# A change to a kernel

A Trainium2 kernel in raw Bass. Each change is traced through the code before it is run; then its result is given, and at the end why.

## The inputs

From the reference program:

~~~python
D_MODEL = 1024
BATCH = 1
SEQ = 256
DEPTH = 1
N_META = 16
S5_GROUP = 16
S5_GROUPS = 32
S5_WIDTH = S5_GROUP * S5_GROUPS
S5_STATE = 64
DT_MIN = 0.001
DT_MAX = 0.1
HG_HEADS = 4
HG_HEAD_DIM = 128
HG_WIDTH = HG_HEADS * HG_HEAD_DIM
CHUNK = 64
N_BRANCH = 2
IN_WIDTH = S5_WIDTH + 4 * HG_WIDTH + N_BRANCH * D_MODEL
IN_SPLITS = (S5_WIDTH, S5_WIDTH + HG_WIDTH, S5_WIDTH + 2 * HG_WIDTH,
             S5_WIDTH + 3 * HG_WIDTH, S5_WIDTH + 4 * HG_WIDTH)
N_EXPERTS = 32
TOP_K = 4
D_EXPERT = D_MODEL
SWIGLU_ALPHA = 1.702
SWIGLU_LIMIT = 7.0
MOE_BLOCK = 256
EPS = 1e-6
kernel_name = "hybrid_s5_hgrn2_moe_meta"
~~~

The reference program's inputs, by name, type and shape:

~~~text
x: float32 [1, 256, 1024]
meta_tokens: float32 [16, 1024]
norm1_gain: float32 [1, 1024]
w_in: float32 [1, 1024, 4608]
s5_lambda_re: float32 [1, 32, 64]
s5_lambda_im: float32 [1, 32, 64]
s5_log_dt: float32 [1, 32]
s5_b_re: float32 [1, 32, 64, 16]
s5_b_im: float32 [1, 32, 64, 16]
s5_c_re: float32 [1, 32, 16, 64]
s5_c_im: float32 [1, 32, 16, 64]
s5_d: float32 [1, 32, 16]
s5_w_glu: float32 [1, 512, 512]
hgrn_lb_logits: float32 [2, 512]
hgrn_norm_gain: float32 [1, 512]
w_branch_s5: float32 [1, 512, 1024]
w_branch_hgrn: float32 [1, 512, 1024]
w_out: float32 [1, 1024, 1024]
norm2_gain: float32 [1, 1024]
w_router: float32 [1, 1024, 32]
b_router: float32 [1, 32]
w_gate_up: float32 [1, 32, 1024, 2048]
b_gate_up: float32 [1, 32, 2048]
w_down: float32 [1, 32, 1024, 1024]
b_down: float32 [1, 32, 1024]
final_norm_gain: float32 [1024]
~~~

## The kernel

This version passes the check below. Parts that the changes do not touch are left out, as marked.

~~~python
from contextlib import ExitStack
import numpy as np
import concourse.bass as bass
from concourse import mybir
F32 = mybir.dt.float32
I32 = mybir.dt.int32
U32 = mybir.dt.uint32
ALU = mybir.AluOpType
ACT = mybir.ActivationFunctionType
AX = mybir.AxisListType.X
P = 128
META, SEQ = 16, 256
TOK = META + SEQ
D = 1024
KD = D // P
# ... lines 16 to 20 left out
TT = SEQ // P
E = 32
TOPK = 4
SLOTS = 64
EXTRA = 20
ITEMS = E + EXTRA
UP, DOWN = 4, 2
PIECES = UP + DOWN
# ... lines 29 to 35 stand in the diff
LEVELS = [64, 32, 16, 8, 4, 2, 1]
MAGIC = 1.5 * 2.0 ** 23
TWO_PI = 6.2831850
# ... lines 39 to 42 left out
C_IS = C_IE + E
C_GC = C_IS + SLOTS
# ... lines 45 to 48 left out
def shape_constants():
# ... lines 50 to 60 left out
    c[:, C_IS:C_IS + SLOTS] = np.arange(SLOTS)
# ... lines 62 to 68 left out
def build(nc, a, out):
    with ExitStack() as ctx:
        def sb(name, shape, dt=F32):
            return ctx.enter_context(nc.sbuf_tensor(name, shape, dt))
        def sem(name):
            return ctx.enter_context(nc.semaphore(name))
        ringf = sb("ring", [P, RING * PC])
        cst = sb("cst", [P, C_ALL])
# ... lines 77 to 85 stand in the diff
        zero_c = sb("zero_c", [P, 4])
        rout = sb("rout", [P, 1400])
        ix = sb("ix", [P, TT, 8], U32)
        idx = sb("idx", [1, ITEMS + 4], I32)
        def at(t, lo, *dims):
            n = int(np.prod(dims))
            v = t[:, lo:lo + n]
            if len(dims) == 1:
                return v
            names = "abcd"[:len(dims)]
            return v.rearrange("p (%s) -> p %s" % (" ".join(names), " ".join(names)),
                               **{k: d for k, d in zip(names, dims)})
        gatesf, w_mix = mixed[:, 0:2 * KD * SEQ], mixed[:, 2 * KD * SEQ:14336]
        gates = gatesf.rearrange("p (a b) -> p a b", a=2 * KD)
        BEYOND = 6144
        def home(place, n=1):
            if HOME[place] < RING:
                return ringf[:, HOME[place] * PC:(HOME[place] + n) * PC]
            lo = BEYOND + (HOME[place] - RING) * PC
            return mixed[:, lo:lo + n * PC]
# ... lines 106 to 109 left out
        iota_s = cst[:, C_IS:C_IS + SLOTS]
        L0 = 6 * PC
        xnT = at(ringf, L0, KD, TOK)
        uT = at(ringf, L0 + 2176, KW, TOK)
        v_m = ringf[0:META, L0 + 3264:L0 + 3264 + W5]
        L1 = 7 * PC
        v_a = at(ringf, L1, TT, W5)
        ogT = at(ringf, L1 + 1024, KW, SEQ)
        blk = at(ringf, L1 + 2048, 4, 4, P)
        win = [at(ringf, s * 4096, KD, 512) for s in range(2)]
        qT = at(ringf, 2 * PC, KW, SEQ)
        kT = at(ringf, 2 * PC + 1024, KW, TOK)
# ... lines 122 to 127 stand in the diff
        NT = TOK
        work = [at(ringf, B0 + i * NT, NT) for i in range(17)]
        turns, rnd, frac = work[0:2], work[2:4], work[4:6]
# ... lines 131 to 142 left out
        xsq = [at(ringf, H0 + 4096, D), at(ringf, H0 + 1536, D)]
        xs = [at(ringf, H0 + 4096, D), at(ringf, H0 + 5120, D)]
# ... lines 145 to 162 left out
        dec = [at(ringf, M0 + 4672, 1024), at(ringf, 2 * PC + 3072, 1024)]
        tmpl = at(rout, 512, 8, 64)
        khTm = rout[0:META, 0:W5]
# ... lines 166 to 195 stand in the diff
        lg, ex, mask = ([rout[:, 64 * j + 32 * t:64 * j + 32 * t + E] for t in range(TT)] for j in range(3))
        mx = [rout[:, 320 + 8 * t:328 + 8 * t] for t in range(TT)]
        nmx = [rout[:, 336 + t:337 + t] for t in range(TT)]
        den = [rout[:, 338 + t:339 + t] for t in range(TT)]
        ixf = [rout[:, 340 + 4 * t:344 + 4 * t] for t in range(TT)]
# ... lines 201 to 210 left out
        islot = at(rout, 1152, TT, ITEMS + 2)
        iwt = at(rout, 1264, TT, ITEMS + 2)
        slot, wt = ([table[:, t, 0:E] for t in range(TT)] for table in (islot, iwt))
        s = {}
        for n in """consts xload0 xload1 meta rows ident_in gain1_in gain1_turned gain1_ready s5rows bload cload glu_w branch5_w branchh_w out_w expert_rows
                    router_w router_b lastgain win0 win0_rest win1 out_stored
                    ones_set u_moved xs_ready turned_x xnT_ready turned_m
                    rows_turned s5rows_turned s5cols_ready s5r_exp s5r_ang s5r_sin s5r_v
                    bz_ready b_turned b_laid c_turned c_laid
                    proj proj_free bu bu_free ph rounded sines xs5 ysum
                    gelu_in gelu_sig g5_ready glu_mm glu_sig q_sig og_sig logf
# ... lines 222 to 228 stand in the diff
                    ct_mm ct_ready ysl_ready comb0 comb1 piece_used w_last xgs_ready xg_turned
                    grow_in down_bias
                    acol dch ach w_gate w_up ohb_ready h_turned hT_ready w_pickw var_in root_out""".split():
            s[n] = sem(n)
        landed = [sem(f"landed{i}") for i in range(PLACES)]
        x_d = a["x"].rearrange("b (t p) d -> p (b t) d", p=P)
        win_d = a["w_in"].rearrange("l (k p) n -> p (l k) n", p=P)
        gu_d = a["w_gate_up"].rearrange("l e (i p u j) n -> p (l e i) u (j n)", i=UP // 2, p=P, u=2)
        gu2_d = a["w_gate_up"].rearrange("l e (i p j) n -> p (l e i) (j n)", i=UP // 2, p=P)
        dn_d = a["w_down"].rearrange("l e (p i q) n -> p (l e) i (q n)", i=DOWN, p=P)
        dn2_d = a["w_down"].rearrange("l e (p q) n -> p (l e) (q n)", p=P)
        GROUPS = [0, 2, 1, 3, 4, 5, 6, 7, 8]
        NG = len(GROUPS)
        V_GROUP = 3
        SUM_PARTS = (NG, 0)
# ... lines 244 to 251 stand in the diff
            else:
# ... lines 253 to 259 stand in the diff
        LAST_ALONE = ALONE - UP - PIECES
# ... lines 261 to 267 stand in the diff
                return q * (16 * ROUND * PIECES // PLACES) + turns
# ... lines 269 to 275 stand in the diff
        @block.sync
        def _(sp):
            for t in range(TT):
                sp.dma_start(x[:, t, :], x_d[:, t, :]).then_inc(s["xload%d" % t], 16)
            for n in range(NG):
# ... lines 281 to 295 left out
                    sp.dma_start(w_glu, a["s5_w_glu"].rearrange("l (k p) n -> p (l k) n", p=P)).then_inc(s["glu_w"], 16)
                if n == 4:
                    sp.dma_start(w_b5, a["w_branch_s5"].rearrange("l (k p) n -> p (l k) n", p=P)).then_inc(s["branch5_w"], 16)
# ... lines 299 to 332 stand in the diff
            def load_more(q, lo, hi, last=False):
                e = None
                for r in range(lo, hi):
                    if e is None or r % PIECES == 0:
                        e = sp.value_load(idx[0:1, bass.ds(q * ROUND + r // PIECES, 1)], min_val=0, max_val=E - 1)
                    if not in_pair(r) or (last and r >= LAST_ALONE):
                        sp.wait_ge(s["piece_used"], q * (ROUND * PIECES) + (r - PLACES + 1))
                        load_piece(sp, e, r)
                    elif r % 2 == 0:
                        sp.wait_ge(s["piece_used"], q * (ROUND * PIECES) + (r - PLACES + 2))
                        load_pair(sp, e, r)
            last_round = sp.value_load(idx[0:1, ITEMS + 3:ITEMS + 4], min_val=(E - HEAD) // ROUND - 1, max_val=(ITEMS - HEAD) // ROUND - 1)
            with sp.Fori(1, last_round) as q:
# ... lines 346 to 358 stand in the diff
            nc.gpsimd.memset(ones[:, :], 1.0).then_inc(s["ones_set"], 1)
            pr = lambda n, k: a[n].rearrange("l (k p) -> (l k) p", p=P)
            pool.dma_start(xm[:, :], a["meta_tokens"]).then_inc(s["meta"], 16)
            pool.dma_start(prow[0:8, :], pr("norm2_gain", 8)).then_inc(s["rows"], 16)
            pool.dma_start(prow[8:16, :], pr("hgrn_lb_logits", 8)).then_inc(s["rows"], 16)
            pool.dma_start(prow[16:20, :], pr("hgrn_norm_gain", 4)).then_inc(s["rows"], 16)
            pool.dma_start(grow[:, :], a["norm2_gain"].rearrange("l (i c) -> (l i) c", c=4 * P)).then_inc(s["grow_in"], 16)
            pool.dma_start(prow[20:24, :], a["s5_d"].rearrange("l (k g) h -> (l k) (g h)", k=4)).then_inc(s["rows"], 16)
# ... lines 367 to 373 left out
        def _(act):
            n_ach = [0]
            def link(ins):
                n_ach[0] += 1
                ins.then_inc(s["ach"], 1)
                act.wait_ge(s["ach"], n_ach[0])
            def f(o, i, fn, **k):
                return nc.scalar.activation(o, i, fn, **k)
            act.dma_start(small[0:ST, 0:2], a["s5_log_dt"].rearrange("l (i g) -> (l i) g", g=2)).then_inc(s["s5rows"], 16)
            act.dma_start(cst[:, 0:P], a["shape_consts"][:, 0:P]).then_inc(s["ident_in"], 16)
            act.dma_start(grow1[:, :], a["norm1_gain"].rearrange("l (k p) -> (l k) p", p=P)).then_inc(s["gain1_in"], 16)
# ... lines 385 to 389 left out
            def mean_root(v, n):
                return f(v, v, ACT.Sqrt, scale=1.0 / D, bias=zero_c[0:n, 2:3])
            nc.scalar.preload_act_table(ACT.Sqrt)
            act.wait_ge(s["var_in"], 1)
            mean_root(small[:, 4:5], P).then_inc(s["root_out"], 1)
            act.wait_ge(s["xload1"], 16)
            link(f(xsq[1], x[:, 1, :], ACT.Square, accum_out=small[:, 5:6]))
            mean_root(small[:, 5:6], P).then_inc(s["root_out"], 1)
            act.wait_ge(s["meta"], 16)
            link(f(xmn, xm[:, :], ACT.Square, accum_out=small[0:META, 8:9]))
            mean_root(small[0:META, 8:9], META).then_inc(s["root_out"], 1)
            act.wait_ge(s["s5rows"], 48)
            f(s5r[:, 2, :].rearrange("p (g n) -> p g n", g=2), small[0:ST, 0:2].unsqueeze(2).to_broadcast([ST, 2, 64]), ACT.Exp)\
# ... lines 403 to 405 left out
            for k in range(4, KD):
                last = f(xnT[:, k, META + P:META + 2 * P], ps[3][:, (k - 4) * P:(k - 3) * P], ACT.Identity, scale=gain1[:, k:k + 1])
# ... lines 408 to 411 left out
            f(s5w[:, 6, :], s5c[:, 1, :], ACT.Sin, scale=TWO_PI).then_inc(s["s5r_sin"], 1)
            f(s5w[:, 7, :], s5c[:, 1, :], ACT.Sin, scale=TWO_PI / 2).then_inc(s["s5r_sin"], 1)
            def turns_of(i):
                if i >= 2:
                    act.wait_ge(s["rounded"], i - 1)
                link(f(turns[i % 2], steps, ACT.Identity, scale=s5c[:, 1, i:i + 1]))
                f(rnd[i % 2], turns[i % 2], ACT.Identity, bias=zero_c[:, 3:4]).then_inc(s["ph"], 1)
            def sines_of(i):
# ... lines 420 to 426 left out
                f(cosT[i % 2], absf, ACT.Sin, scale=-TWO_PI, bias=zero_c[:, 1:2]).then_inc(s["sines"], 1)
            n_proj = [0]
            def proj_copy(dst, rows=P):
# ... lines 430 to 432 left out
                f(dst, ps[n % 2][0:rows, 0:dst.free_size()], ACT.Copy).then_inc(s["proj_free"], 1)
# ... lines 434 to 450 left out
            for c in range(2):
                for g in range(2):
                    last = f(cz[:, c, :, g * 64:(g + 1) * 64], cn[:, c], ACT.Identity,
                             scale=cst[:, C_GC + 2 * c + g:C_GC + 2 * c + g + 1])
            last.then_inc(s["c_ready"], 1)
            next_proj()
            for i in range(ST):
# ... lines 458 to 468 left out
                if i == 0:
                    act.wait_ge(s["c_turned"], 1)
                    for c in range(2):
                        last = f(blk[:, 2 + c, :, :], ps[6 + c][:, :].rearrange("p (a n) -> p a n", a=4), ACT.Copy)
# ... lines 473 to 475 left out
                if i == ST - 2:
                    act.wait_ge(s["acol"], 1)
                    link(f(small[:, 20:24], small[:, 16:20], ACT.Sigmoid, scale=-1.0))
                    f(small[:, 24:28], small[:, 20:24], ACT.Identity, scale=-1.0, bias=ones[:, 0:1])
                    link(f(kT, kT, ACT.Sigmoid))
                    for h in range(HEADS):
                        last = f(kT[:, h, :], kT[:, h, :], ACT.Identity, scale=small[:, 24 + h:25 + h], bias=small[:, 20 + h:21 + h])
# ... lines 483 to 486 left out
            f(kc.rearrange("p (a n) -> p a n", a=KW), kT[:, :, META:TOK], ACT.Identity, scale=-1.0, bias=ones[:, 0:1])
            act.wait_ge(s["logf"], 1)
            f(kT[:, :, 0:META], kT[:, :, 0:META], ACT.Identity, scale=-1.0, bias=ones[:, 0:1]).then_inc(s["kc_ready"], 1)
# ... lines 490 to 499 left out
            f(yt, yt, ACT.Sigmoid, scale=GELU_C).then_inc(s["gelu_sig"], 1)
# ... lines 501 to 522 left out
            for b in range(2):
                act.wait_ge(s["ms_mm"], b + 1)
                f(oms[:, 512 * b:512 * b + 512], ps[6 + b][:, :], ACT.Sqrt, scale=1.0 / P, bias=zero_c[:, 2:3])\
                    .then_inc(s["rms_out"], 1)
            def lay_sum(n, t, lo, hi, bank):
# ... lines 528 to 553 stand in the diff
            combine_parts(0)
            def one_item(w):
                act.wait_ge(s["gate_in"], w + 1)
                f(sgm, gt, ACT.Sigmoid, scale=1.702).then_inc(s["gate_sg"], 1)
                lay_gathered(w + 1, 2)
                combine_parts(w + 1)
                act.wait_ge(s["piece_used"], (w + 1) * PIECES)
                f(ysl, ps[2][:, :], ACT.Copy).then_inc(s["ysl_ready"], 1)
# ... lines 562 to 569 left out
            f(sgm, gt, ACT.Sigmoid, scale=1.702).then_inc(s["gate_sg"], 1)
            combine_parts(n_items)
            act.wait_ge(s["piece_used"], n_items * PIECES)
            f(ysl, ps[2][:, :], ACT.Copy).then_inc(s["ysl_ready"], 1)
            nc.scalar.preload_act_table(ACT.Sqrt)
            for t in range(TT):
                act.wait_ge(s[("comb0", "comb1")[t]], n_items + 1)
                link(f(squares, banks[3 - t][:, :], ACT.Square, accum_out=small[:, 40 + t:41 + t]))
                f(small[:, 40 + t:41 + t], small[:, 40 + t:41 + t], ACT.Sqrt, scale=1.0 / D, bias=zero_c[:, 2:3])\
                    .then_inc(s["root_out"], 1)
        @block.tensor
        def _(pe):
            def mm(o, l, r, start, stop):
                return nc.tensor.matmul(o, l, r, start=start, stop=stop, skip_group_check=True)
            def tr(o, i, n=P):
                return nc.tensor.transpose(o, i, ident[0:n, 0:n])
            def keep_warm(n, bank=2):
                for _ in range(n):
                    mm(ps[bank][:, 0:P], ones[:, :], ones[:, :], True, True)
# ... lines 589 to 592 left out
            tr(ps[6][:, 0:8], grow1[:, :], 8).then_inc(s["gain1_turned"], 1)
            for t in range(TT):
                pe.wait_ge(s["xs_ready"], t + 1)
                for k in range(KD):
                    last = tr(ps[2 * t + k // 4][:, (k % 4) * P:(k % 4 + 1) * P], xs[t][:, k * P:(k + 1) * P])
# ... lines 598 to 600 left out
            for k in range(KD):
                last = tr(ps[5][:, k * META:(k + 1) * META], xmn[:, k * P:(k + 1) * P], META)
# ... lines 603 to 605 left out
            for j in range(3):
                last = tr(ps[4][:, j * ST:(j + 1) * ST], s5r[:, j, :], ST)
# ... lines 608 to 610 left out
            def proj_tile(n, m):
                q = n_proj[0]
                n_proj[0] += 1
                if (n, m) == SUM_PARTS:
                    pe.wait_ge(s["proj_free"], PROJ.index((V_GROUP, 2)) + 1)
                    mm(ps[q % 2][0:META, :], cst[:, C_SEL:C_SEL + META], v_parts, True, True).then_inc(s["proj"], 1)
# ... lines 617 to 624 left out
                for k in range(KD):
# ... lines 626 to 628 left out
                    elif g == V_GROUP:
                        lo, hi = ((META, META + P), (META + P, TOK))[m]
                        last = mm(ps[q % 2][0:hi - lo, :], xnT[:, k, lo:hi], win[n % 2][:, k, :], k == 0, k == KD - 1)
                    else:
                        lo = 0 if g in (0, 2) else META
# ... lines 634 to 663 left out
            pe.wait_ge(s["rows"], 64)
# ... lines 665 to 719 left out
            def glu(b):
                for m in (2 * b, 2 * b + 1):
                    for k in range(KW):
                        last = mm(ps[6 + b][:, (m % 2) * SEQ:(m % 2 + 1) * SEQ], w_glu[:, k, m * P:(m + 1) * P], g5[:, k, :],
# ... lines 724 to 740 left out
            for h in range(HEADS):
                hs = slice(h * P, (h + 1) * P)
                mm(ps[6][:, hs], khTm[:, hs], v_m[:, hs], h == 0, h == 3)
            for h in range(HEADS):
                hs = slice(h * P, (h + 1) * P)
                last = mm(ps[7][:, hs], khT[:, h, :], v_a[:, 0, hs], h == 0, h == 3)
# ... lines 747 to 752 left out
            for h in range(HEADS):
                for c in range(TT):
                    j = 2 * h + c
                    o = ps[4 + j // 4][:, (j % 4) * P:(j % 4 + 1) * P]
                    mm(o, (st0, st1)[c][:, h, :], qe[:, j * P:(j + 1) * P], j % 4 == 0, False)
                    last = mm(o, v_a[:, c, h * P:(h + 1) * P], stot[:, j, :], False, j % 4 == 3)
            last.then_inc(s["o_mm"], 1)
            def branch(br, m):
                w, y = ((w_b5, y5), (w_bh, yh))[br]
                b, j = m // 2, m % 2
                for k in range(KW):
                    last = mm(ps[4 * br + b][:, j * SEQ:(j + 1) * SEQ], w[:, k, m * P:(m + 1) * P], y[:, k, :],
# ... lines 765 to 773 left out
            for b in range(2):
                mm(ps[6 + b][:, :], ones[:, :], o2[:, 512 * b:512 * b + 512], True, True).then_inc(s["ms_mm"], 1)
            for m in range(2, KD):
# ... lines 777 to 779 left out
            for m in range(KD):
                branch(1, m)
            def times_w_out(t, lo, hi, bank):
# ... lines 783 to 789 stand in the diff
                for k in range(lo, hi):
                    last = tr(ps[bank][:, (k - lo) * P:(k - lo + 1) * P], x[:, t, k * P:(k + 1) * P])
                last.then_inc(s["sum_turned"], 1)
            def logits(t, lo, hi, ready):
                pe.wait_ge(s["sumT_ready"], ready)
                for k in range(lo, hi):
                    last = mm(ps[(1, 5)[t]][:, 0:E], sumT[:, k, t * P:(t + 1) * P], wrt[:, k, :], k == 0, k == KD - 1)
                return last
            def add_bias(b):
                for h in range(2):
                    rows = slice(E * (2 * b + h), E * (2 * b + h + 1))
                    last = mm(ps[b][SLOTS * h:SLOTS * (h + 1), :], ohb[rows, :], bgu[rows, :], True, False)
# ... lines 802 to 811 stand in the diff
            times_w_out(1, 0, 512, 2)
            turn_sum(2, 0, 4, 8, 5)
            times_w_out(1, 512, 768, 3)
            pe.wait_ge(s["wrt_ready"], 1)
            logits(0, 0, 8, 2).then_inc(s["logit_mm"], 1)
# ... lines 817 to 821 left out
            logits(1, 2, 4, 3)
            pe.wait_ge(s["mask_ready"], 1)
            mm(ps[1][:, 64:64 + E], tri, mask[0], True, True).then_inc(s["rank_mm"], 1)
# ... lines 825 to 831 stand in the diff
            mm(ps[5][:, 64:64 + E], tri, mask[1], True, False)
            mm(ps[5][:, 64:64 + E], ones[:, :], mask[0], False, True).then_inc(s["rank_mm"], 1)
            for t in range(TT):
                last = mm(ps[3][0:E, 0:1], mask[t], ones[:, 0:1], t == 0, t == TT - 1)
            last.then_inc(s["rank_mm"], 1)
            pe.wait_ge(s["expert_rows"], 64)
# ... lines 838 to 844 stand in the diff
                pe.wait_ge(s["cnt_ready"], 1)
                pe.wait_ge(s["ysl_ready"], 2)
                mm(ps[2][0:E, 0:1], tri[0:E, 0:E], cx, True, True)
                mm(ps[2][0:1, 1:2], ones[0:E, 0:1], cx, True, True).then_inc(s["start_mm"], 1)
            def slots_in_rows():
                pe.wait_ge(s["slot_ready"], 1)
                pe.wait_ge(s["count_ready"], 1)
                for t in range(TT):
                    tr(ps[2][0:E, t * P:(t + 1) * P], slot[t])
                    last = tr(ps[2][0:E, (2 + t) * P:(3 + t) * P], wt[t])
                last.then_inc(s["tr_mm"], 1)
            def further_items():
# ... lines 857 to 859 left out
                for t in range(TT):
                    o = ps[2][:, P * t:P * (t + 1)]
                    mm(o[:, 0:EXTRA], slT[:, t * P:(t + 1) * P], further, True, False)
                    mm(o[:, 0:EXTRA], neg, ohc, False, True)
                    mm(o[:, 64:64 + EXTRA], wtT[:, t * P:(t + 1) * P], further, True, True)
                mm(ps[2][0:1, 2 * P:2 * P + EXTRA], cst[0:E, C_PI:C_PI + 1], further, True, True).then_inc(s["item_mm"], 1)
            def gather(w, bank):
# ... lines 867 to 879 stand in the diff
                for t in range(TT):
                    last = tr(ps[3][:, t * P:(t + 1) * P], pickw[:, t, :, :].rearrange("p a b -> p (a b)"))
                last.then_inc(s["ct_mm"], 1)
            def add_last(w, first=False):
                pe.wait_ge(s["ct_ready"], w + 1)
                pe.wait_ge(s["ysl_ready"], w + 1)
                for t, sm in ((0, "comb0"), (1, "comb1")):
                    for b in range(2):
# ... lines 888 to 894 stand in the diff
                w = m if q is None else pe.snap(q * ROUND + m)
                last_item = last_round and m == HEAD + ROUND - 1
# ... lines 897 to 906 stand in the diff
                    add_bias(0)
                    add_bias(1).then_inc(s["ohb_used"], 1)
                for i in range(UP):
                    piece = place(i).rearrange("p (j b c h x) -> p j b h c x", j=2, b=2, h=2, x=8)
                    for j in range(2):
                        for b in range(2):
                            for h in range(2):
                                last = mm(ps[b][SLOTS * h:SLOTS * (h + 1), :], xgT[:, i % 2, j, i // 2, :], piece[:, j, b, h, :, :],
                                          False, i == UP - 1 and j == 1)
                    last.then_inc(s["piece_used"], 1)
                    if q is None and i == 1 and m >= HEAD + ROUND - 4:
# ... lines 918 to 922 left out
                    if q is None and m == 2 and i == 0:
# ... lines 924 to 931 left out
                for c in range(4):
                    last = tr(ps[3][:, c * P:(c + 1) * P], up.rearrange("p (c q) -> p q c", q=4)[:, c, :])
                last.then_inc(s["h_turned"], 1)
                if not last_item:
                    turn_gathered(on(w + 1), 1)
                pe.wait_ge(s["hT_ready"], w + 1)
                for i in range(DOWN):
                    piece = place(UP + i)
                    for c in range(4):
                        for h in range(2):
                            last = mm(ps[2][SLOTS * h:SLOTS * (h + 1), :], hT[:, c, i, :],
                                      piece[:, c * D + 512 * h:c * D + 512 * h + 512], i == 0 and c == 0, i == DOWN - 1 and c == 3)
                    last.then_inc(s["piece_used"], 1)
                    if i == 0:
                        turn_last(on(w + 2))
            for m in range(HEAD + ROUND):
                item(m)
            pe.wait_ge(s["count_ready"], 1)
            n_rounds = pe.value_load(idx[0:1, ITEMS + 2:ITEMS + 3], min_val=(E - HEAD) // ROUND, max_val=(ITEMS - HEAD) // ROUND)
            last_round = pe.value_load(idx[0:1, ITEMS + 3:ITEMS + 4], min_val=(E - HEAD) // ROUND - 1, max_val=(ITEMS - HEAD) // ROUND - 1)
            with pe.Fori(1, last_round) as q:
                for m in range(HEAD, HEAD + ROUND):
                    item(m, q)
            for m in range(HEAD, HEAD + ROUND):
                item(m, last_round, True)
            add_last(n_rounds * ROUND + HEAD)
        @block.vector
        def _(dve):
            n_dch = [0]
            V = nc.vector
            def link(ins):
                n_dch[0] += 1
                ins.then_inc(s["dch"], 1)
                dve.wait_ge(s["dch"], n_dch[0])
            def tt(o, i0, i1, op):
                return V.tensor_tensor(out=o, in0=i0, in1=i1, op=op)
            def ts(o, i, s1, s2, op0, op1=None):
                return V.tensor_scalar(o, i, s1, s2, op0, op1) if op1 is not None else V.tensor_scalar(o, i, s1, None, op0)
            def stt(o, i0, sc, i1, op0, op1):
                return V.scalar_tensor_tensor(out=o, in0=i0, scalar=sc, in1=i1, op0=op0, op1=op1)
            def wide(col, n):
                return col.unsqueeze(2).to_broadcast([col.shape[0], col.shape[1], n])
            MU, AD, SU = ALU.mult, ALU.add, ALU.subtract
# ... lines 975 to 987 left out
            V.tensor_tensor_reduce(xsq[0], x[:, 0, :], x[:, 0, :], 1.0, 0.0, MU, AD, small[:, 4:5]).then_inc(s["var_in"], 1)
            scaled(1, small[:, 4:5], small[:, 6:7], xs[0], x[:, 0, :]).then_inc(s["xs_ready"], 1)
# ... lines 990 to 992 left out
            scaled(2, small[:, 5:6], small[:, 7:8], xs[1], x[:, 1, :]).then_inc(s["xs_ready"], 1)
            lay_turned(0, 0)
            scaled(3, small[0:META, 8:9], small[0:META, 9:10], xmn, xm).then_inc(s["xm_ready"], 1)
# ... lines 996 to 1015 left out
            ts(turn, turn, -0.5, None, ALU.max).then_inc(s["s5r_ang"], 1)
# ... lines 1017 to 1044 left out
            def fraction(i):
# ... lines 1046 to 1048 left out
                stt(frac[i % 2], rnd[i % 2], MAGIC, turns[i % 2], SU, SU).then_inc(s["rounded"], 1)
# ... lines 1050 to 1067 left out
            tt(small[:, 16:20], pcol[:, 20:24], pcol[:, 16:20], SU).then_inc(s["acol"], 1)
# ... lines 1069 to 1074 left out
            for i in range(ST):
# ... lines 1076 to 1107 left out
                tt(xim[i % 8], rot[1][:, z], rot[3][:, z], AD).then_inc(s["xs5"], 1)
# ... lines 1109 to 1176 left out
            for h in range(HEADS):
                last = stt(ogT[:, h, :], ogT[:, h, :], pcol[:, 24 + h:25 + h], osg[:, h, :], MU, MU)
# ... lines 1179 to 1207 left out
            for h in range(HEADS):
                last = stt(st1[:, h, :], st0[:, h, :], eb[:, h * SEQ + P - 1:h * SEQ + P], ps[7][:, h * P:(h + 1) * P], MU, AD)
# ... lines 1210 to 1215 left out
            def merge(br, b):
                dve.wait_ge(s["gate_sig"], 2 * br + 2)
                dve.wait_ge(s["br_mm"], 8 * br + 2 * b + 2)
                return tt((mrg[:, 2 * b:2 * b + 2, :], gates[:, KD + 2 * b:KD + 2 * b + 2, :])[br],
                          ps[4 * br + b][:, :].rearrange("p (a n) -> p a n", a=2),
                          gates[:, br * KD + 2 * b:br * KD + 2 * b + 2, :], MU)
# ... lines 1222 to 1231 left out
            for b in range(4):
                link(merge(1, b))
                tt(mrg[:, 2 * b:2 * b + 2, :], mrg[:, 2 * b:2 * b + 2, :], gates[:, KD + 2 * b:KD + 2 * b + 2, :], AD)\
                    .then_inc(s["mrg_ready"], 1)
# ... lines 1236 to 1241 stand in the diff
            V.tensor_copy(oh[:, 0:E], ident[0:E, 0:E])
            for g in range(1, 4):
                V.tensor_copy(oh_up[g - 1][:, 0:E], ident[E * g:E * (g + 1), E * g:E * (g + 1)])
# ... lines 1245 to 1247 left out
            def expert_of(w):
                return V.tensor_copy(ohb, oh_all[:, bass.ds(w, 1)].to_broadcast([P, SLOTS]))
            expert_of(0).then_inc(s["ohb_ready"], 1)
            def add_mixers(n, t, lo, hi, bank):
# ... lines 1252 to 1258 stand in the diff
                V.reciprocal(small[:, 34 + t:35 + t], small[:, 32 + t:33 + t]).then_inc(s["inv_ready"], 1)
            def chosen(t):
                dve.wait_ge(s["inv_ready"], t + 1)
                dve.wait_ge(s["logit_mm"], t + 1)
                link(stt(lg[t], ps[(1, 5)[t]][:, 0:E], small[:, 34 + t:35 + t], brt, MU, AD))
# ... lines 1264 to 1266 left out
                link(tt(hit, iota_e.unsqueeze(1).to_broadcast([P, TOPK, E]), ix[:, t, 0:TOPK].unsqueeze(2).to_broadcast([P, TOPK, E]), ALU.is_equal))
                V.tensor_reduce(mask[t], hit.rearrange("p k e -> p e k"), AX, AD).then_inc(s["mask_ready"], 1)
                ts(nmx[t], mx[t][:, 0:1], -1.0, None, MU).then_inc(s["logits_in"], 1)
# ... lines 1270 to 1278 stand in the diff
            dve.wait_ge(s["router_w"], 16)
            tt(wrt, wrt, wide(gain2, E), MU).then_inc(s["wrt_ready"], 1)
            dve.wait_ge(s["router_b"], 16)
            add_mixers(1, 0, 0, 512, 0)
            add_mixers(2, 0, 512, 1024, 1)
            dve.wait_ge(s["mixed"], 2)
# ... lines 1285 to 1290 left out
            dve.wait_ge(s["mixed"], 5)
            second_norm(1)
            dve.wait_ge(s["mask_ready"], 1)
# ... lines 1294 to 1298 left out
            dve.wait_ge(s["mask_ready"], 2)
# ... lines 1300 to 1303 left out
            ts(slot[0], slot[0], -4096.0, None, AD)
            dve.wait_ge(s["pick_ready"], 1)
            link(ts(slot[1], slot[1], -4096.0, None, AD))
            both = range(TT)
            dve.wait_ge(s["rank_mm"], 3)
            link(V.tensor_copy(cnt, ps[3][0:E, 0:1]))
            link(ts(cx, cnt, float(SLOTS), None, ALU.is_gt))
            for j in (2, 3):
                ins = stt(cx, cnt, float(SLOTS * j), cx, ALU.is_gt, AD)
# ... lines 1313 to 1315 left out
            dve.wait_ge(s["exped"], TT)
            link([tt(ex[t], ex[t], mask[t], MU) for t in both][-1])
            link([V.tensor_reduce(den[t], ex[t], AX, AD) for t in both][-1])
            link([V.reciprocal(den[t], den[t]) for t in both][-1])
            for t in both:
                last = ts(wt[t], ex[t], den[t], None, MU)
            last.then_inc(s["slot_ready"], 1)
            def take_gathered(w, bank):
                dve.wait_ge(s["xg_turned"], w + 1)
                tt(xgT.rearrange("p b j h n -> p (b j h) n"), ps[bank][:, :].rearrange("p (a n) -> p a n", a=KD),
                   wide(gain_x, SLOTS), MU).then_inc(s["xg_ready"], 1)
            take_gathered(0, 7)
            dve.wait_ge(s["slot_ready"], 1)
            for t in range(TT):
                last = V.tensor_copy(pickw[:, t, :, 0:E], wt[t].unsqueeze(1).to_broadcast([P, 2, E]))
            last.then_inc(s["w_pickw"], 1)
            def one_item(w, more=True):
                if more:
                    picks(w + 1).then_inc(s["pick_ready"], 1)
                dve.wait_ge(s["piece_used"], w * PIECES + UP)
                pair = [ps[b][:, :].rearrange("p (f g) -> p g f", g=2) for b in range(2)]
                for b in range(2):
                    last = ts(gt[:, 256 * b:256 * (b + 1)], pair[b][:, 0, :], LIMIT, None, ALU.min)
                last.then_inc(s["gate_in"], 1)
                for b in range(2):
                    last = ts(up[:, 256 * b:256 * (b + 1)], pair[b][:, 1, :], LIMIT, -LIMIT, ALU.min, ALU.max)
                last.then_inc(s["w_gate"], 1)
                dve.wait_ge(s["w_gate"], w + 1)
                stt(up, up, 1.0, gt, AD, MU).then_inc(s["w_up"], 1)
                dve.wait_ge(s["w_up"], w + 1)
                dve.wait_ge(s["gate_sg"], w + 1)
                tt(up, up, sgm, MU).then_inc(s["h_done"], 1)
                dve.wait_ge(s["h_turned"], w + 1)
                V.tensor_copy(hT, ps[3][:, :].rearrange("p (a b c) -> p a b c", a=4, b=2)).then_inc(s["hT_ready"], 1)
                dve.wait_ge(s["ct_mm"], w + 1)
                for t in range(TT):
                    for h in range(2):
                        last = ts(pickw[:, t, h, :], iota_s, islot[:, t, bass.ds(w, 1)], iwt[:, t, bass.ds(w, 1)],
                                  ALU.is_equal, MU)
# ... lines 1355 to 1363 left out
            link(ts(half[:, 0:1], ps[2][0:1, 1:2], 1.0 / ROUND, 0.4, MU, AD))
            link(ts(half[:, 0:1], half[:, 0:1], MAGIC, None, AD))
            link(ts(half[:, 0:1], half[:, 0:1], MAGIC, None, SU))
            ts(idx[0:1, ITEMS + 2:ITEMS + 3], half[:, 0:1], float((E - HEAD) // ROUND), None, AD)
            ts(idx[0:1, ITEMS + 3:ITEMS + 4], half[:, 0:1], float((E - HEAD) // ROUND - 1), None, AD)
            ts(idx[0:1, ITEMS + 1:ITEMS + 2], half[:, 0:1], float(ROUND), float(E - 1), MU, AD)
            ts(idx[0:1, ITEMS:ITEMS + 1], half[:, 0:1], float(ROUND), float(E), MU, AD).then_inc(s["count_ready"], 1)
            js, ja, jb = (j3[:, EXTRA * k:EXTRA * (k + 1)] for k in range(3))
            link(ts(js, iota_e[0:E, 0:EXTRA], first, None, SU))
            ts(ja, js, 0.0, None, ALU.is_ge)
            link(ts(jb, js, cx, None, ALU.is_lt))
# ... lines 1375 to 1377 left out
            link(ts(js, js, 1.0, None, AD))
# ... lines 1379 to 1385 left out
            for t in range(TT):
                V.tensor_copy(islot[:, t, E:ITEMS], ps[2][:, P * t:P * t + EXTRA])
# ... lines 1388 to 1395 left out
            dve.wait_ge(s["lastgain"], 16)
            for t in range(TT):
                dve.wait_ge(s["root_out"], 6 + t)
# ... lines 1399 to 1405 stand in the diff
        "b_down", "final_norm_gain"]
def kernel(**inputs):
    import concourse.bacc as bacc
# ... lines 1409 to 1416 left out
    out = nc.dram_tensor("out_0", (1, SEQ, D), F32, kind="ExternalOutput").ap()
# ... lines 1418 to 1420 left out
~~~

## The check

Each version is built for the chip and then run in the instruction-level simulator with its race detector on. The run must end, and the outputs must be finite and agree with the reference within bounds. A version can fail by a data race, a semaphore race, a deadlock, NaN or inf, wrong values, a read of memory that it has not written, or a refusal by the build. The simulator fills memory that was never written with NaN and refuses most reads of bytes that still belong to an earlier tile.

## Change 1, to the kernel above

~~~diff
--- before.py
+++ after.py
@@ -29,7 +29,8 @@
 PC = 4096
 PLACES = 10
 HEAD, ROUND = 2, 5
-HOME = [4, 5, 2, 3, 8, 9, 6, 7, 0, 1]
+HOME = [5, 2, 3, 8, 9, 6, 7, 0, 1, 4]
+PARKED = PLACES
 RING = 8
 EPS = 1e-6
 LIMIT = 7.0
@@ -77,9 +78,7 @@
         x = sb("x", [P, TT, D])
         mixed = sb("mixed", [P, 14336])
         ones = sb("ones", [P, P])
-        prow = sb("prow", [24, P])
-        grow1 = sb("grow1", [8, P])
-        grow = sb("grow", [2, 4 * P])
+        spare = sb("spare", [P, 1024])
         pcol = sb("pcol", [P, 40])
         s5c = sb("s5c", [P, 4, ST])
         small = sb("small", [P, 64])
@@ -122,6 +121,9 @@
         bT = at(ringf, 2 * PC + 2112, KW, TOK)
         xmn = ringf[0:META, 2 * PC:2 * PC + D]
         xm = ringf[0:META, 2 * PC + 1024:2 * PC + 1024 + D]
+        grow = ringf[0:2, 2 * PC + 3520:2 * PC + 3520 + 4 * P]
+        prow = ringf[0:24, L0 + 3776:L0 + 3776 + P]
+        grow1 = ringf[0:8, L0 + 3904:L0 + 3904 + P]
         s5r = at(ringf[0:ST], 2 * PC + 2112, 8, P)
         s5w = at(ringf, 2 * PC + 3136, 9, ST)
         B0 = 3 * PC
@@ -166,30 +168,33 @@
         o2 = at(w_mix, 0, 1024)
         yh = at(w_mix, 0, KW, SEQ)
         orn = at(w_mix, 1024, 1024)
-        w_out = at(ringf, 0, KD, D)
+        w_out = [at(ringf, PC * b, KD, 512) for b in range(2)]
         mrg = at(ringf, L0, KD, SEQ)
         w_glu = at(w_mix, 0, KW, W5)
         w_b5 = at(w_mix, 2048, KW, D)
         w_bh = at(w_mix, 6144, KW, D)
-        x2 = at(mixed, 0, TT, D)
+        parked = mixed[:, 0:PC]
         sumT = at(mixed, 2048, KD, SEQ)
         squares = at(mixed, 2048, D)
-        gt = at(mixed, 2048, 512)
-        sgm = at(mixed, 2560, 512)
-        up = at(mixed, 3072, 512)
-        hT = at(mixed, 3584, 4, 2, SLOTS)
+        up = at(spare, 0, 512)
+        sgm = at(spare, 512, 512)
+        iota_hi = mixed[:, 4864:4864 + SLOTS]
+        dummy = spare[:, :]
+        gt = at(mixed, 5632, 512)
+        hT = at(mixed, 5632, 4, 2, SLOTS)
         bgu = at(mixed, 4096, 512)
         xgT = at(mixed, 4608, 2, 2, 2, SLOTS)
         wrt = at(mixed, 4608, KD, E)
         lgq = at(mixed, 4864, TT, P)
         xgS = at(mixed, 5120, 512)
-        brt = mixed[:, 5120:5120 + E]
-        ysl = at(mixed, 5632, 512)
+        brt = mixed[:, 5632:5632 + E]
+        ysl = at(mixed, 5120, 512)
         ctr = at(cst, C_MASK, SEQ)
         pick = at(cst, C_MASK + 256, TT, SLOTS)
         pickw = at(cst, C_MASK + 384, TT, 2, SLOTS)
         ohb = cst[:, C_MASK + 640:C_MASK + 640 + SLOTS]
         fgain = ringf[:, HOME[2] * PC:HOME[2] * PC + D]
+        result = at(ringf, HOME[2] * PC + 2048, TT, D)
         gain1, gain2, gain_x = pcol[:, 0:8], pcol[:, 8:16], pcol[:, 32:40]
         banks = [ctx.enter_context(nc.psum_tensor(f"ps{2 * i}", [P, 1024], F32)) for i in range(4)]
         ps = [banks[i // 2][:, 512 * (i % 2):512 * (i % 2) + 512] for i in range(8)]
@@ -222,7 +227,7 @@
                     kq_ready kc_ready og_gated c_ready decay_in decay_out level_in level_mm level_used diag_mm
                     eb_out kh_in kh_exp kh_ready kh_turned khT_ready st_mm st1_ready stot_ready
                     qe_ready o_mm o2_ready ms_mm yh_ready y5_ready gate_sig br_mm mrg_ready wo_mm
-                    x2_ready logit_mm logits_in exped mask_ready
+                    parked0 parked1 logit_mm logits_in exped mask_ready
                     rank_mm slot_ready tr_mm cnt_ready start_mm oh_ready item_mm idx_ready
                     rms_out pcol_in inv_m xm_ready ohb_used mixed sum_turned sumT_ready wrt_ready inv_ready count_ready og_used first_picks
                     pick_ready gathered xg_ready gate_in gate_sg h_done
@@ -244,8 +249,10 @@
         PROJ = [(n, m) for n in range(NG) for m in range(3 if GROUPS[n] == V_GROUP else 4)]
         PROJ.insert(PROJ.index((V_GROUP + 1, 1)), SUM_PARTS)
         LOOP_TILES = [(3, 1), (2, 1), (2, 1), (1, 2), (2, 1), (2, 1), (2, 1), (2, 0)]
+        def turn_of(r):
+            return r - (r > PARKED)
         def load_piece(q, e, r):
-            i, place = r % PIECES, r % PLACES
+            i, place = r % PIECES, turn_of(r) % PLACES
             if i < UP:
                 q.dma_start(home(place).rearrange("p (a n) -> p a n", a=1), gu_d[:, bass.ds(e * (UP // 2) + i // 2, 1), i % 2, :])\
                     .then_inc(landed[place], 16)
@@ -253,7 +260,7 @@
                 q.dma_start(home(place).rearrange("p (a n) -> p a n", a=1), dn_d[:, bass.ds(e, 1), i - UP, :])\
                     .then_inc(landed[place], 16)
         def load_pair(q, e, r):
-            i, place = r % PIECES, r % PLACES
+            i, place = r % PIECES, turn_of(r) % PLACES
             src = gu2_d[:, bass.ds(e * (UP // 2) + i // 2, 1), :] if i < UP else dn2_d[:, bass.ds(e, 1), :]
             q.dma_start(home(place, 2).rearrange("p (a n) -> p a n", a=1), src).then_inc(landed[place], 16)
         ALONE = PLACES + ROUND * PIECES
@@ -261,7 +268,7 @@
         def in_pair(r):
             return r % (ROUND * PIECES) // 2 != PLACES // 2
         def landing(r, q, last):
-            turns = 16 * (r // PLACES + 1)
+            turns = 16 * (turn_of(r) // PLACES + 1)
             if q is None:
                 return turns
             if r % 2 == 0:
@@ -269,7 +276,7 @@
             if in_pair(r) and not (last and r >= LAST_ALONE):
                 return None
             once_more = 16 * (ALONE // PLACES) + 16
-            if r % PLACES != 1:
+            if turn_of(r) % PLACES:
                 return once_more
             return q * 16 + once_more + (16 if last and r > LAST_ALONE + PLACES else 0)
         block = ctx.enter_context(nc.Block())
@@ -299,34 +306,46 @@
                 if n == 5:
                     sp.dma_start(w_bh, a["w_branch_hgrn"].rearrange("l (k p) n -> p (l k) n", p=P)).then_inc(s["branchh_w"], 16)
             sp.wait_ge(s["proj"], len(PROJ))
-            sp.dma_start(w_out, a["w_out"].rearrange("l (k p) n -> p (l k) n", p=P)).then_inc(s["out_w"], 16)
+            for b in range(2):
+                sp.dma_start(w_out[b], a["w_out"].rearrange("l (k p) n -> p (l k) n", p=P)[:, :, 512 * b:512 * b + 512])\
+                    .then_inc(s["out_w"], 16)
             sp.wait_ge(s["o_mm"], 1)
-            for r in (0, 1, 2):
-                load_piece(sp, 0, r)
+            for r in (0, 1, 9):
+                load_piece(sp, r // PIECES, r)
             sp.wait_ge(s["og_used"], 1)
-            load_piece(sp, 1, 7)
+            load_piece(sp, 1, 6)
             sp.wait_ge(s["yh_ready"], 2)
             sp.wait_ge(s["br_mm"], 8)
-            for r in (3, 4):
+            for r in (2, 3):
                 load_piece(sp, 0, r)
             sp.wait_ge(s["br_mm"], 16)
             sp.dma_start(wrt, a["w_router"].rearrange("l (k p) n -> p (l k) n", p=P)).then_inc(s["router_w"], 16)
             sp.dma_start(brt, a["b_router"].to_broadcast([P, E])).then_inc(s["router_b"], 16)
+            load_piece(sp, 0, 4)
+            def park(h):
+                sp.dma_start(parked[:, 2048 * h:2048 * h + 2048].rearrange("p (a n) -> p a n", a=1),
+                             dn_d[:, bass.ds(PARKED // PIECES, 1), PARKED % PIECES - UP, 2048 * h:2048 * h + 2048])\
+                    .then_inc(s["parked%d" % h], 16)
+            sp.wait_ge(s["mrg_ready"], 1)
+            park(0)
             for g in range(4):
                 b, h = g // 2, g % 2
                 sp.dma_start(bgu[E * g:E * (g + 1), :].rearrange("p (c x) -> p c x", x=8),
                              a["b_gate_up"].rearrange("l e (c h x) -> (l e) c h x", h=2, x=8)[:, 64 * b:64 * b + 64, h, :])\
                     .then_inc(s["expert_rows"], 16)
-            load_piece(sp, 0, 5)
             sp.wait_ge(s["ysl_ready"], 1)
             for h in range(2):
                 sp.dma_start(ysl[SLOTS * h:SLOTS * h + E, :],
                              a["b_down"].rearrange("l e n -> (l e) n")[:, 512 * h:512 * h + 512]).then_inc(s["down_bias"], 16)
+            sp.wait_ge(s["wo_mm"], 3)
+            load_piece(sp, 1, 7)
             sp.wait_ge(s["wo_mm"], 5)
-            for r in (6, 8, 9):
-                load_piece(sp, 1, r)
-            for r in range(PLACES, PLACES + ROUND * PIECES):
-                sp.wait_ge(s["piece_used"], r - PLACES + 1)
+            load_piece(sp, 1, 8)
+            load_piece(sp, 0, 5)
+            sp.wait_ge(s["logit_mm"], 2)
+            park(1)
+            for r in range(PARKED + 1, ALONE):
+                sp.wait_ge(s["piece_used"], r - PLACES + (r > PARKED + PLACES))
                 load_piece(sp, r // PIECES, r)
             sp.wait_ge(s["idx_ready"], 1)
             rounds = sp.value_load(idx[0:1, ITEMS + 2:ITEMS + 3], min_val=(E - HEAD) // ROUND, max_val=(ITEMS - HEAD) // ROUND)
@@ -346,13 +365,13 @@
                 load_more(q, PLACES, ALONE)
             load_more(last_round, PLACES, ALONE, True)
             load_more(rounds, PLACES, HEAD * PIECES)
-            sp.wait_ge(s["piece_used"], rounds * (ROUND * PIECES) + (HEAD * PIECES - PLACES + 1))
+            sp.wait_ge(s["piece_used"], rounds * (ROUND * PIECES) + (HEAD * PIECES - PLACES + 2))
             sp.dma_start(fgain, a["final_norm_gain"].rearrange("(o n) -> o n", o=1).to_broadcast([P, D])).then_inc(s["lastgain"], 16)
             for t in range(TT):
                 for b in range(2):
                     hs = slice(512 * b, 512 * b + 512)
                     sp.wait_ge(s["w_last"], 2 * t + b + 1)
-                    sp.dma_start(out.rearrange("b (t p) d -> p (b t) d", p=P)[:, t, hs], x2[:, t, hs]).then_inc(s["out_stored"], 16)
+                    sp.dma_start(out.rearrange("b (t p) d -> p (b t) d", p=P)[:, t, hs], result[:, t, hs]).then_inc(s["out_stored"], 16)
             sp.wait_ge(s["out_stored"], 16 * 2 * TT)
         @block.gpsimd
         def _(pool):
@@ -528,26 +547,21 @@
                 act.wait_ge(s["sum_turned"], n)
                 f(sumT[:, lo:hi, t * P:(t + 1) * P], ps[bank][:, 0:(hi - lo) * P].rearrange("p (a n) -> p a n", a=hi - lo), ACT.Copy)\
                     .then_inc(s["sumT_ready"], 1)
-            def normed(t):
-                act.wait_ge(s["inv_ready"], t + 1)
-                f(x2[:, t, :], x[:, t, :], ACT.Identity, scale=small[:, 34 + t:35 + t]).then_inc(s["x2_ready"], 1)
             lay_sum(1, 0, 0, 4, 4)
             root(2, small[:, 32:33])
             lay_sum(2, 0, 4, 8, 5)
-            normed(0)
             lay_sum(3, 1, 0, 4, 6)
             lay_sum(4, 1, 4, 6, 7)
             lay_sum(5, 1, 6, 8, 4)
             root(3, small[:, 33:34])
-            normed(1)
             act.wait_ge(s["logits_in"], TT)
             for t in range(TT):
                 f(ex[t], lg[t], ACT.Exp, bias=nmx[t]).then_inc(s["exped"], 1)
             nc.scalar.preload_act_table(ACT.Sigmoid)
-            def lay_gathered(w, bank):
+            def lay_gathered(w, bank, dst=xgS):
                 act.wait_ge(s["gathered"], w + 1)
-                f(xgS, ps[bank][:, :], ACT.Copy).then_inc(s["xgs_ready"], 1)
-            lay_gathered(0, 6)
+                f(dst, ps[bank][:, :], ACT.Copy).then_inc(s["xgs_ready"], 1)
+            lay_gathered(0, 6, up)
             def combine_parts(w):
                 act.wait_ge(s["ct_mm"], w + 1)
                 f(ctr, ps[3][:, 0:SEQ], ACT.Copy).then_inc(s["ct_ready"], 1)
@@ -783,7 +797,7 @@
                 for k in range(KD):
                     if t == 0 and lo == 0 and k % 2 == 0:
                         pe.wait_ge(s["mrg_ready"], k // 2 + 1)
-                    last = mm(ps[bank][:, 0:hi - lo], mrg[:, k, t * P:(t + 1) * P], w_out[:, k, lo:hi], k == 0, k == KD - 1)
+                    last = mm(ps[bank][:, 0:hi - lo], mrg[:, k, t * P:(t + 1) * P], w_out[lo // 512][:, k, lo % 512:lo % 512 + hi - lo], k == 0, k == KD - 1)
                 last.then_inc(s["wo_mm"], 1)
             def turn_sum(n, t, lo, hi, bank):
                 pe.wait_ge(s["mixed"], n)
@@ -802,10 +816,10 @@
                 return last
             def gather_part(t):
                 for h in range(2):
-                    last = mm(ps[6][SLOTS * h:SLOTS * (h + 1), :], pick[:, t, :], x2[:, t, 512 * h:512 * h + 512],
+                    last = mm(ps[6][SLOTS * h:SLOTS * (h + 1), :], pick[:, t, :], x[:, t, 512 * h:512 * h + 512],
                               t == 0, t == TT - 1)
                 return last
-            pe.wait_ge(s["out_w"], 16)
+            pe.wait_ge(s["out_w"], 32)
             times_w_out(0, 0, 512, 0)
             times_w_out(0, 512, 1024, 1)
             turn_sum(1, 0, 0, 4, 4)
@@ -825,7 +839,6 @@
             logits(1, 4, 6, 4)
             logits(1, 6, 8, 5).then_inc(s["logit_mm"], 1)
             pe.wait_ge(s["first_picks"], 1)
-            pe.wait_ge(s["x2_ready"], 1)
             gather_part(0)
             keep_warm(4)
             pe.wait_ge(s["mask_ready"], 2)
@@ -838,7 +851,6 @@
             pe.wait_ge(s["ohb_ready"], 1)
             add_bias(0)
             pe.wait_ge(s["pick_ready"], 1)
-            pe.wait_ge(s["x2_ready"], 2)
             gather_part(1).then_inc(s["gathered"], 1)
             add_bias(1).then_inc(s["ohb_used"], 1)
             def first_of_further():
@@ -867,13 +879,13 @@
                 pe.wait_ge(s["pick_ready"], w + 1)
                 for t in range(TT):
                     for h in range(2):
-                        last = mm(ps[bank][SLOTS * h:SLOTS * (h + 1), :], pick[:, t, :], x2[:, t, 512 * h:512 * h + 512],
+                        last = mm(ps[bank][SLOTS * h:SLOTS * (h + 1), :], pick[:, t, :], x[:, t, 512 * h:512 * h + 512],
                                   t == 0, t == TT - 1)
                 last.then_inc(s["gathered"], 1)
-            def turn_gathered(w, bank):
+            def turn_gathered(w, bank, rows=xgS):
                 pe.wait_ge(s["xgs_ready"], w + 1)
                 for j in range(4):
-                    last = tr(ps[bank][:, j * P:(j + 1) * P], xgS.rearrange("p (c j) -> p j c", j=4)[:, j, :])
+                    last = tr(ps[bank][:, j * P:(j + 1) * P], rows.rearrange("p (c j) -> p j c", j=4)[:, j, :])
                 last.then_inc(s["xg_turned"], 1)
             def turn_last(w1):
                 pe.wait_ge(s["w_pickw"], w1)
@@ -888,7 +900,7 @@
                         hs = slice(SLOTS * b, SLOTS * (b + 1))
                         last = mm(ps[(6, 4)[t] + b][:, :], ctr[hs, t * P:(t + 1) * P], ysl[hs, :], first, True)
                     last.then_inc(s[sm], 1)
-            turn_gathered(0, 7)
+            turn_gathered(0, 7, up)
             def add_tokens(t, b):
                 mm(ps[(6, 4)[t] + b][:, :], ident, x[:, t, 512 * b:512 * b + 512], False, True)
             def item(m, q=None, last_round=False):
@@ -897,10 +909,14 @@
                 on = (lambda v: v) if q is None else pe.snap
                 def place(i):
                     r = m * PIECES + i
+                    if q is None and r == PARKED:
+                        pe.wait_ge(s["parked0"], 16)
+                        pe.wait_ge(s["parked1"], 16)
+                        return parked
                     count = landing(r, q, last_round)
                     if count is not None:
-                        pe.wait_ge(landed[r % PLACES], count)
-                    return home(r % PLACES)
+                        pe.wait_ge(landed[turn_of(r) % PLACES], count)
+                    return home(turn_of(r) % PLACES)
                 pe.wait_ge(s["xg_ready"], w + 1)
                 if m > 0:
                     pe.wait_ge(s["ohb_ready"], w + 1)
@@ -1236,6 +1252,7 @@
             V.memset(ysl, 0.0).then_inc(s["ysl_ready"], 1)
             V.memset(pickw, 0.0)
             V.memset(neg, -float(SLOTS))
+            ts(iota_hi, iota_s, 4096.0, None, AD)
             V.memset(oh[:, ITEMS:ITEMS + 2], 0.0)
             V.memset(islot[:, :, ITEMS:ITEMS + 2], 0.0)
             V.memset(iwt[:, :, ITEMS:ITEMS + 2], 0.0)
@@ -1252,7 +1269,7 @@
                 dve.wait_ge(s["wo_mm"], n)
                 tt(x[:, t, lo:hi], ps[bank][:, 0:hi - lo], x[:, t, lo:hi], AD).then_inc(s["mixed"], 1)
             def second_norm(t):
-                link(V.tensor_tensor_reduce(x2[:, t, :], x[:, t, :], x[:, t, :], 1.0, 0.0, MU, AD, small[:, 32 + t:33 + t]))
+                link(V.tensor_tensor_reduce(dummy, x[:, t, :], x[:, t, :], 1.0, 0.0, MU, AD, small[:, 32 + t:33 + t]))
                 ts(small[:, 32 + t:33 + t], small[:, 32 + t:33 + t], 1.0 / D, EPS, MU, AD).then_inc(s["var_in"], 1)
             def inverse(t):
                 dve.wait_ge(s["root_out"], 4 + t)
@@ -1270,9 +1287,9 @@
             def slots_of(t):
                 link(stt(slot[t], mask[t], 4096.0, ps[(1, 5)[t]][:, 64:64 + E], MU, AD))
             def first_pick(t):
-                return ts(pick[:, t, :], iota_s, 4096.0, slot[t][:, 0:1], AD, ALU.is_equal)
+                return ts(pick[:, t, :], iota_hi, slot[t][:, 0:1], small[:, 34 + t:35 + t], ALU.is_equal, MU)
             def pick_part(t, w):
-                return ts(pick[:, t, :], iota_s, islot[:, t, bass.ds(w, 1)], None, ALU.is_equal)
+                return ts(pick[:, t, :], iota_s, islot[:, t, bass.ds(w, 1)], small[:, 34 + t:35 + t], ALU.is_equal, MU)
             def picks(w):
                 pick_part(0, w)
                 return pick_part(1, w)
@@ -1399,7 +1416,7 @@
                 link(V.reciprocal(small[:, 42 + t:43 + t], small[:, 40 + t:41 + t]))
                 for b in range(2):
                     hs = slice(512 * b, 512 * b + 512)
-                    stt(x2[:, t, hs], ps[(6, 4)[t] + b], small[:, 42 + t:43 + t], fgain[:, hs], MU, MU).then_inc(s["w_last"], 1)
+                    stt(result[:, t, hs], ps[(6, 4)[t] + b], small[:, 42 + t:43 + t], fgain[:, hs], MU, MU).then_inc(s["w_last"], 1)
 _INS = ["x", "meta_tokens", "norm1_gain", "w_in", "s5_lambda_re", "s5_lambda_im", "s5_log_dt", "s5_b_re",
         "s5_b_im", "s5_c_re", "s5_c_im", "s5_d", "s5_w_glu", "hgrn_lb_logits", "hgrn_norm_gain", "w_branch_s5",
         "w_branch_hgrn", "w_out", "norm2_gain", "w_router", "b_router", "w_gate_up", "b_gate_up", "w_down",
~~~

### Trace

1. Hunks in order.
- `HOME` is rotated, and `PARKED = PLACES` = 10 is new.
- `prow`, `grow1` and `grow` move into the ring, and `spare` [P, 1024] is added.
- `w_out` becomes two halves. `x2` goes. `parked` is mixed 0..4096; `up` and `sgm` move to `spare`; `gt`, `hT` and `brt` go to 5632; `ysl` goes to 5120; `iota_hi` is 4864..4928. `result` is new.
- Semaphores `parked0` and `parked1` replace `x2_ready`.
- `turn_of` enters `load_piece`, `load_pair` and `landing`.
- SP: a new head load order, `park(h)`, new `piece_used` thresholds, `fgain` one piece later, stores from `result`.
- ACT: `normed` is removed and the first gather is laid into `up`.
- PE: the split `w_out`, gathers from `x`, and `place` reads `parked` for piece 10.
- DVE: `iota_hi`, `dummy`, picks scaled by `small[:, 34 + t]`, and `result`.

2. Ring buffers for small inputs. L0 is 24576. `v_m` ends at L0+3776, `prow` covers 3776..3904 and `grow1` 3904..4032, below L1 at 4096. `uT` ends at 3264. `grow` is 2·PC+3520..4032. It shares bytes with `dec[1]` (2·PC+3072..4096), and its reader is in left-out lines, so that order is not visible here.

3. Head loads. Is each home free?
- After `o_mm`, pieces 0, 1 and 9 go to homes 5, 2 and 4, the set the old 0, 1, 2 used.
- Piece 6 goes to home 7 after `og_used`, as old piece 7 did.
- Pieces 2 and 3 go to homes 3 and 8 at the old point.
- Piece 4 goes to home 9 (mixed 10240..14336), which is the end of `w_bh`, read until `br_mm` 16. SP waits for that.
- Piece 7 goes to home 0 = `w_out[0]`, whose last reader is `times_w_out(1, 0, 512, 2)`, the third `wo_mm`; the wait is 3.
- Pieces 8 and 5 (homes 1 and 6, the second `w_out` half and `mrg`) wait for `wo_mm` 5. All free.

4. Parking. `park(0)` writes mixed 0..2048, the first half of `gates`, read by `merge(0, b)`. The first `mrg_ready` follows `link(merge(1, 0))` on DVE, after those merges. `merge(1, ·)` reads the half from 2048 up. `park(1)` writes 2048..4096 = `sumT`, whose last readers precede `logit_mm` 2. PE waits for both counts of 16 on separate semaphores.

5. Moved DVE names. `iota_hi` lies in old `w_mix` (768..832, `yh`). It is written after the last `merge(1, 3)`, whose wait is `br_mm` 16, so branch readers are done. `wrt` ends at 4864, so the router DMA misses it. `first_pick` compares 4096+j with `slot` and then multiplies by the inverse root, which `chosen` already waited for through `inv_ready`. Two [P,1] fp32 scalars of one dtype are legal on VectorE. Scaling the pick rather than the row gives the same normed row.

6. `ysl` and `xgS` now share 5120..5632. `add_last(w)` waits for `ysl_ready` w+1, and its issue point relative to `gather(w+1)` is in left-out lines. The first gather goes to `up`, so the zeroed `ysl` with its bias rows is spared. Nothing printed shows a clash. `result` is 14336..16384 in the ring and `fgain` 12288..13312, which are disjoint.

7. Static piece loop, `range(PARKED + 1, ALONE)` = 11..39.
- r=11: turn 10, place 0, wait 11−10+0 = 1; piece 0 is used at count 1.
- r=20: turn 19, place 9, wait 10; piece 9 is used at 10.
- r=21: turn 20, place 0, wait 12; piece 11 is used at 12.
- r=30: turn 29, place 9, wait 21, after piece 20.
- r=31: turn 30, place 0, wait 22, after piece 21.
- r=39: turn 38, place 8, wait 30; turn 28 is piece 29, used at 30.

The static part holds. After it, `landed[9]` is 48 (r = 9, 20, 30) and `landed[0]` is 64 (r = 0, 11, 21, 31).

8. Dynamic pairs. For even r above 10 the turn is odd, so pairs start at place 1 (homes 2,3), 3 (8,9), 5 (6,7), 7 (0,1) or 9 (4, then 5 for place 0). All are contiguous. At q=1, r=12 waits for 34; turn 42's predecessor 32 is piece 33, used at 34. Pairs hold.

9. The single pieces of a round. `in_pair(r)` is false for r%30 of 10 and 11. `load_more(q, PLACES, ALONE)` starts at r=10, so at q=1 that is absolute piece 40. Which place does it take? `turn_of(10)` = 10 − (10 > 10) = 10, so `place` = 10 % 10 = 0. Who reads piece 40? `item(6)` at i=4 has r=40: `turn_of(40)` = 39, place 9, and `landing(40, None)` = 16·(39//10+1) = 64 on `landed[9]`. Loader and reader disagree: the parked exception means absolute piece 10 only, but r=10 also stands for 40, 70 and so on. The parked branch in PE's `place` does not cover it, since the loader never goes through that function.

10. Following it. At q=1, r=10, SP passes `piece_used` ≥ 30+(10−10+1) = 31 and issues the DMA into place 0, home 5, ring 20480..24576. Place 0 then holds turn 30 = piece 31. PE raises `piece_used` to 31 at the end of piece 30, and then reads home 5 for piece 31, reaching 32 only afterwards. So the DMA write and the matmul reads of piece 31 are unordered. The wait of 31 is right for place 9 (turn 29 = piece 30) and one too low for place 0.

11. Next, r=11 at q=1 waits for 32, and `turn_of(11)` = 10 gives place 0 again. Piece 41's DMA writes the same 16 KiB per partition as the DMA of step 10, with no wait on `landed[0]` between. The Trainium skill's page on DMA says two DMAs through the same engine are not ordered and that only the completion semaphore orders them. Thus a second unordered pair, write against write, exists on every schedule. Both also add to `landed[0]` while in flight, so a wait such as `landed[0]` ≥ 80 for piece 41 can be met by a mixture.

12. Further on, `landed[9]` stays at 48. The next increment of place 9 is the pair r=20 at q=1, which needs `piece_used` ≥ 42, while PE stands at piece 40 with the count at 40. That is a hang, but later in time. If it did not hang, piece 40 would read old weights.

13. Is the round path taken? The minimum `last_round` is (32−2)//5−1 = 5, so `Fori(1, last_round)` runs q=1 on every input.

14. Weighing. The mis-placed load is certain. The first conflict met is the DMA into home 5 against PE's reads of piece 31, then DMA against DMA on home 5. The mixed counts on `landed[0]` arise alongside, and the hang on `landed[9]` comes after. The forecast is a failure by a data race in the ring, with the deadlock as the main alternative report.

Verdict before the run: it fails with a data race (chance of passing: 4 in 100).

### Result

The version failed with a data race.

~~~text
RaceCondition: Single-core race (core 0)
WRITE(ring) without proper synchronization with prior op READ(ring) which is PE instruction #1067, but this WRITE is only synchronized with PE instructions through #1066. The current op is SDMA packets on HWDGE queue of SP (qSPDynamicHW) engines 0,1,2,3,4,5,6,7,8,9,10,11,12,13,14,15 (#71 on engine 0).
Prior Instruction I-2515 :  PE Matmult wait:S[landed0]>=64 out=[dt.float32@ps0_set:[[1024, 64], [1, 512]]] in=[dt.float32@ring_set+20480:[[32768, 128], [16, 64], [1, 8]], dt.float32@mixed_set+4864:[[14336, 128], [1, 64]]] start_tensor_calc=False stop_tensor_calc=False tile_size=(128, 64) tile_position=(0, 0) 
Current Instruction I-220 :  SP DMACopy out=[dt.float32@ring_set+20480:[[32768, 128], [1, 4096]], R64[SP_bcreg0_lo:SP_bcreg0_hi]] in=[dt.float32@in_w_down_set:R[SP_tmp_218][[8192, 128], [1, 4096]], R64[SP_bcreg0_lo:SP_bcreg0_hi]] queue=qSPDynamicHW mode=Copy oob_is_err=True cce_op=AluOpType.bypass single_packet=False ant_dge_precooked=True  update:S[landed0]+=16
~~~

## Trying a fix

Steps 9 and 10 found this fault. The write to `ring_set+20480` from `in_w_down_set` is round 1's `r = 10`, absolute piece 40, sent to place 0. The matmul waiting for `landed0>=64`, PE #1067, reads piece 31 there; SP is synchronized only through #1066. Piece 40 needs place 9.

~~~diff
--- before.py
+++ after.py
@@ -251,5 +251,5 @@
         LOOP_TILES = [(3, 1), (2, 1), (2, 1), (1, 2), (2, 1), (2, 1), (2, 1), (2, 0)]
         def turn_of(r):
-            return r - (r > PARKED)
+            return r - (r >= PARKED)
         def load_piece(q, e, r):
             i, place = r % PIECES, turn_of(r) % PLACES
~~~

Round index 10 now gives turn 9, place 9, home 4, free at count 31 in round 1. `landed[9]` goes 48 to 64, as piece 40's reader expects, and place 0 receives only piece 41, reaching 80. Static calls never pass 10, so the other counts stand. The later rounds and the final stores have not yet been run. `iota_hi` overlaps `lgq`, whose use is left out, so wrong values remain possible, but are less likely than a pass. Chance of passing: 84 in 100.

The patched version passed the check.

The pass confirms the one-line repair: round index 10 now selects place 9, and later rounds and final stores pass the simulator. It was not run on a chip. The patch cures the fault, adds no wait and gives up no part of the change. The forecast speaks of `lgq`, "whose use is left out"; in fact no printed line uses it, and whether a left-out line does is not visible. The pass shows no wrong values from that overlap.

## Why change 1 failed

A refill must be ordered after the last reader of the buffer that it overwrites. This rule comes from the message and the code.

Before the change, `r % PLACES` sent 10 and 40 alike to place 0, and the wait of 31 matched piece 30, which stood there. Parking piece 10 moved every later piece one place back, so the same wait now fits place 9.

A chip is harmed too: nothing holds the DMA behind the matmuls, and `landed[9]` stays short for piece 40 (not run).

The trace in hindsight. The trace's forecast was right, and steps 9 and 10 decided it.

Step 3 is false in "the end of `w_bh`": `w_bh` starts at 4096 + 6144 = 10240 and fills all of 10240..14336. Its wait still holds.

Step 5 did not test `iota_hi` against `lgq`, both at 4864. The patched version keeps both names and passes.

The second pair of step 11 (two DMAs into home 5) and the hang on `landed[9]` of step 12 were not reported. Both follow from the same call, and the patched version has neither. Steps 2 and 6 left orders to left-out lines; the pass reports no fault there in the simulator.

To carry over. When an index mapping gains an exception for one absolute number, check every caller that passes a number relative to a loop round. Compute the loader's slot and the reader's slot for the first dynamic trip at that number.
